# A change to a kernel

A Trainium2 kernel in raw Bass. Each change is traced through the code before it is run; then its result is given, and at the end why.

## The inputs

From the reference program:

~~~python
D_MODEL = 1024
BATCH = 1
SEQ = 256
DEPTH = 2
D_MIX = D_MODEL
GLA_HEADS = 4
GLA_DK = 64
GLA_DV = 128
GLA_QK = GLA_HEADS * GLA_DK
GLA_WIDTH = GLA_HEADS * GLA_DV
GLA_LOWRANK = 16
GLA_TAU = 16.0
GLA_CHUNK = 64
SSD_HEADS = 8
SSD_HEADDIM = 64
SSD_WIDTH = SSD_HEADS * SSD_HEADDIM
SSD_GROUPS = 2
SSD_STATE = 64
SSD_BC = SSD_GROUPS * SSD_STATE
SSD_CONV = 4
SSD_CONV_DIM = SSD_WIDTH + 2 * SSD_BC
SSD_CHUNK = 128
D_FF = 3584
N_EXPERTS = 8
TOP_K = 2
EPS = 1e-6
IN_SIZES = (GLA_QK, GLA_QK, GLA_WIDTH, GLA_WIDTH, GLA_LOWRANK,
            SSD_WIDTH, SSD_WIDTH, SSD_BC, SSD_BC, SSD_HEADS)
IN_SPLITS = [int(s) for s in np.cumsum(IN_SIZES)[:-1]]
D_IN_PROJ = int(sum(IN_SIZES))
DEPTH_2 = 1
GRID_W = 64
CTX_LEN = 256
N_MOD = 6
D_HY = 512
HY_ORDER = 2
HY_BANDS = 16
HY_EMB = 1 + 2 * HY_BANDS
HY_FFN = 64
HY_DECAY_TARGET = 1e-2
HY_FAST_PCT = 0.3
HY_SLOW_PCT = 1.5
NA_HEADS = 8
HEAD_DIM = 64
D_NA = NA_HEADS * HEAD_DIM
WIN_ROWS = 8
WIN_COLS = 16
ROPE_THETA = 10000.0
def setup_inputs(seed=0):
    out = dict(first_inputs(seed))
    for name, value in second_inputs(seed + 1).items():
        if name != "x":
            out[name + "_2"] = value
    return out
def setup_inputs(seed=0):
    import zlib
    import numpy as np
    out = dict(_drawn_inputs(seed))
    spreads = {}
    factors = {'gla_norm_w': 3.875,
     'conv_b': 3.036,
     'ssd_norm_w': 3.441,
     'norm1_g_2': 3.35,
     'b_in_2': 2.815,
     'hy_conv_b_2': 3.485,
     'hy_f1_b_2': 4.127,
     'hy_f2_b_2': 3.364,
     'hy_f3_b_2': 3.024,
     'hy_sin_freq_2': 6.095,
     'q_norm_g_2': 8.0,
     'k_norm_g_2': 22.097,
     'na_rpb_2': 64.0,
     'norm2_g_2': 8.0,
     'peer_u_2': 2.783}
    for name, (base, spread) in spreads.items():
        noise = np.random.default_rng([zlib.crc32(name.encode()), seed]).standard_normal(out[name].shape)
        drawn = base * np.exp(spread * noise) if base else spread * noise
        out[name] = jnp.asarray(drawn.astype(out[name].dtype))
    for name, factor in factors.items():
        out[name] = (out[name] * factor).astype(out[name].dtype)
    return out
~~~

## The kernel

This version passes the check below. Parts that the changes do not touch are left out, as marked.

~~~python
import math
from collections import deque
from contextlib import ExitStack
import numpy as np
import concourse.bass as bass
from concourse import mybir
ALU = mybir.AluOpType
ACT = mybir.ActivationFunctionType
AX = mybir.AxisListType
F32 = mybir.dt.float32
U32 = mybir.dt.uint32
BF16 = mybir.dt.bfloat16
I32 = mybir.dt.int32
F32R = mybir.dt.float32r
D = 1024
L = 256
EPS = 1e-6
SLOT = 4096
NSLOT = 5
ARENA = 22848
NPART = 10
NHIGH = 6
BIG = -3.0e38
def layout(items):
    at, out = 0, {}
    for name, n in items:
        out[name] = (at, n)
        at += n
    return out, at
NARROW = ([("c", 8), ("c2", 16)]
# ... lines 31 to 35 left out
WIDE = [("gla_a_w0", 256), ("gla_a_w1", 256), ("f1w", 64), ("f2w", 64), ("f3w", 64), ("bv", 512)]
PV, NPV = layout(NARROW + WIDE)
NNARROW = sum(n for _, n in NARROW)
CS, NCS = layout([("ident", 128), ("ones", 128), ("bones", 128), ("perm", 128), ("tri", 128), ("iota", 128),
                  ("iota16", 16), ("scan64", 256), ("scan128", 256), ("iota8", 8)])
MS, NMS = layout([("gla", 128), ("ssd", 128), ("col", 256)])
HC, NHC = layout([("C", 512), ("S", 512), ("CI", 512), ("SI", 512), ("dec", 1024), ("ropeC", 256),
# ... lines 43 to 46 left out
    def __getattr__(self, name):
        return self
    def __call__(self, *args, **kw):
        return self
    def __enter__(self):
        return self
    def __exit__(self, *args):
        return False
class Count:
    def __init__(self, sems):
        self.sems, self.at, self.counting = sems, {}, True
        self.restart()
    def restart(self):
        self.n = dict.fromkeys(self.sems, 0)
        self.stage(next(iter(self.sems)))
    def stage(self, name):
        self.name, self.sem = name, self.sems[name]
    def mark(self, inst, name=None):
        inst.then_inc(self.sem, 1)
        self.n[self.name] += 1
        if name is not None:
            self.at[name] = self.now
        return inst
    @property
    def now(self):
        return (self.sem, self.n[self.name])
    def __getitem__(self, name):
        return self.at.get(name, (self.sem, 1)) if self.counting else self.at[name]
class Psum:
    def __init__(self, banks):
        self.banks, self.emptied = banks, {}
        self.restart()
    def restart(self):
        self.n, self.held, self.bank, self.before = {}, {}, {}, {}
    def place(self, name, among=range(8)):
        n = self.n.get(among, 0)
        i, self.n[among] = among[n % len(among)], n + 1
        self.before[name], self.held[i], self.bank[name] = self.held.get(i), name, self.banks[i]
        return self.banks[i]
    def free(self, name):
        return self.emptied.get(self.before[name])
class Ring:
    def __init__(self, bufs, sems):
        self.bufs, self.sems, self.emptied, self.loaded, self.buf, self.slot = bufs, sems, {}, {}, {}, {}
        self.restart()
    def restart(self):
        self.n, self.order, self.held, self.before = 0, list(range(len(self.bufs))), {}, {}
        self.bytes = [0] * len(self.bufs)
    def place(self, name):
        s = self.order[self.n % len(self.order)]
        self.n += 1
        self.bytes[s] += 16
        self.before[name], self.held[s], self.buf[name], self.slot[name] = self.held.get(s), name, self.bufs[s], s
        self.loaded[name] = (self.sems[s], self.bytes[s])
        return self.bufs[s], self.sems[s]
    def free(self, name):
        return self.emptied.get(self.before[name])
STAGES = ("ada", "norm0", "mix0", "ffn0", "norm1", "mix1", "moe", "moe2", "second", "peer")
HALF = (4, 5, 6, 7)
WORK = (5, 6, 7)
ASIDE = (2, 3, 6, 7)
NOWN = 7
def row_places():
    turn, had, out = deque(range(NOWN + 4)), {}, []
    joins = {44: (NOWN + 4, NOWN + 5), 76: (NOWN + 6, NOWN + 7), 84: (NOWN + 8, NOWN + 9)}
    for i in range(256):
        turn.extendleft(joins.get(i, ()))
        b = turn.popleft()
        turn.append(b)
        out.append((b, had.get(b)))
        had[b] = i
    return out
ROWS = row_places()
NROWS = NOWN + 10
def program(nc, T):
    with ExitStack() as ctx:
        def sb(name, n, dt=F32):
            return ctx.enter_context(nc.sbuf_tensor(name, [128, n], dt))[:, :]
        def sem(name):
            return ctx.enter_context(nc.semaphore(name))
        P = Count({s: sem(f"pe_{s}") for s in STAGES})
        V = Count({s: sem(f"dve_{s}") for s in STAGES})
        A = Count({s: sem(f"act_{s}") for s in STAGES})
        G = Count({s: sem(f"pool_{s}") for s in STAGES})
        pv = sb("pv", NPV)
        cs = sb("cs", NCS)
        ms = sb("ms", NMS, U32)
        xT = sb("xT", 2048).rearrange("p (k t) -> p k t", k=8)
        mods = sb("mods", 4 * 48)
        small = sb("small", 32)
        accb = sb("accb", 1024)
        selb = sb("sel", 1024)
        with ExitStack() as stage:
            hflat = stage.enter_context(nc.sbuf_tensor("h", [128, 2048], F32))[:, :]
            slots = [stage.enter_context(nc.sbuf_tensor(f"ring{i}", [128, SLOT], F32))[:, :] for i in range(NSLOT)]
            arena = stage.enter_context(nc.sbuf_tensor("arena", [128, ARENA], F32))[:, :]
        hflat_r = sb("h_r", 2048, F32R)
        slots_r = [sb(f"ring_r{i}", SLOT, F32R) for i in range(NSLOT)]
        arena_r = sb("arena_r", ARENA, F32R)
        hT = hflat.rearrange("p (k t) -> p k t", k=8)
        hc = arena[:, ARENA - NHC:ARENA]
# ... lines 148 to 151 left out
        psum = ctx.enter_context(nc.psum_tensor("ps", [128, 4096], F32))[:, :]
        ps = Psum([psum[:, 512 * i:512 * i + 512] for i in range(8)])
        in_pv, in_x, in_cs, in_wide, in_sel, in_ms = [(sem(f"{n}_loaded"), 16) for n in
                                                      ("pv", "x", "cs", "wide", "sel", "ms")]
# ... lines 156 to 158 left out
        def pvc(name, i=0, n=1, rows=128):
            o = PV[name][0] + i
            return pv[0:rows, o:o + n]
        def cst(name, rows=128, cols=None):
            o, n = CS[name]
            return cs[0:rows, o:o + (cols or n)]
        def hcc(name, rows=128):
            o, n = HC[name]
            return hc[0:rows, o:o + n]
        def msk(name, n):
            return ms[:, MS[name][0]:MS[name][0] + n]
        def v4(x, k):
            return x.rearrange("p (k t) -> p k t", k=k)
        class Arena:
            def __init__(self, limit=ARENA):
                self.at, self.limit = 0, limit
            def __call__(self, n):
                a, self.at = self.at, self.at + n
                assert self.at <= self.limit, (self.at, self.limit)
                return arena[:, a:a + n]
# ... lines 179 to 183 left out
            def __init__(self, name, w, n, s, stride, ncond, bias, outs):
                self.name, self.w, self.n, self.s, self.stride = (name, n), w[n], n, s, stride
                self.ncond, self.bias, self.outs = ncond, bias, outs
# ... lines 187 to 224 left out
        def ffn_memory():
            buf, m = Arena(), Views()
            m.acts = [v4(buf(1024), 4) for _ in range(2)]
            m.sil = [buf(256) for _ in range(2)]
            return m
# ... lines 230 to 235 left out
            def both(n):
                o = buf.at
                buf(2 * n)
                return arena_r[:, o:o + n], arena_r[:, o + n:o + 2 * n]
# ... lines 240 to 287 left out
        def peer_memory():
# ... lines 289 to 303 left out
            m.scr = arena[:, buf.at:buf.at + 2312]
            m.own = [buf(2048) for _ in range(NOWN)]
            return m
        def row_count(i):
            return 16 * sum(b == ROWS[i][0] for b, _ in ROWS[:i + 1])
        def row_buffer(i):
            b, had = ROWS[i]
            if b < NOWN:
                return pr.own[b], P["rows", had] if had is not None else P["tokens", 0, 1]
            n, h = divmod(b - NOWN, 2)
            s = ring.slot["w_pq", n] if n < 4 else ring.slot["keys"]
            used = P["pq", 2 * n + 1] if n < 4 else P["pscore", 7]
            return slots[s][:, 2048 * h:2048 * h + 2048], P["rows", had] if had is not None else used
        mx, fm, mo, se2, pr = mixer_memory(), ffn_memory(), moe_memory(), second_memory(), peer_memory()
        def moe_units(turn):
            for i in range(57):
                if i < 56:
                    for w in ("mg", "mu"):
                        for h in range(2):
                            yield w, turn, i, h
                if i:
                    for h in range(2):
                        yield "md", turn, i - 1, h
        units = [u for turn in range(2) for u in moe_units(turn)]
        unit_at = {u: n for n, u in enumerate(units)}
        def cols_of(name, n=512):
            return v4(ring.buf[name][:, 0:8 * n], 8)
        def rows_of(name, n=4, cols=D):
            return v4(ring.buf[name][:, 0:n * cols], n)
        def acc(m):
            return ps.banks[m // 2][:, 256 * (m % 2):256 * (m % 2) + 256]
        def half(b, j):
            return b[:, 256 * j:256 * j + 256]
        def sp(e):
            def load(name, src, rows=128):
                base, loaded = ring.place(name)
                if ring.free(name):
                    e.wait_ge(*ring.free(name))
                e.dma_start(base[0:rows, 0:src.shape[1]], src).then_inc(loaded, 16)
            def load_ada(t):
                load(t.name, t.w)
# ... lines 345 to 369 left out
            def experts(turn):
                for unit in moe_units(turn):
                    w, _, i, h = unit
                    base, loaded = parts.place(unit)
                    if parts.free(unit):
                        e.wait_ge(*parts.free(unit))
                    elif unit_at[unit] % 2 == 0:
                        tile = ring.held[parts.slot[unit] // 2]
                        if tile in ring.emptied:
                            e.wait_ge(*ring.emptied[tile])
                    e.dma_start(base, T[{"mg": "moe_w_gate", "mu": "moe_w_up", "md": "moe_w_down"}[w]][i][
                        :, 2048 * h:2048 * h + 2048]).then_inc(loaded, 16)
# ... lines 382 to 416 left out
        def pe(e):
            def bank(name, among=range(8)):
                b = ps.place(name, among)
                if ps.free(name):
                    e.wait_ge(*ps.free(name))
                return b
            def summed(out, pairs):
                for i, (a, b) in enumerate(pairs):
                    last = e.matmul(out, a, b, start=(i == 0), stop=(i == len(pairs) - 1))
                return last
            def turned(b, ins):
                at = 0
                for x in ins:
                    k, m = x.shape
                    last = e.transpose(b[0:m, at:at + k], x, ident[0:k, 0:k])
                    at += k
                return last
            def arrived(name):
                e.wait_ge(*ring.loaded[name])
            def done(name):
                ring.emptied[name] = P.now
            def proj(tile, c0, nch, rhs, name, among=range(8)):
                for m0 in range(0, nch, 2):
                    b = bank((*name, m0 // 2), among)
                    for j in range(2):
                        c = c0 + 128 * (m0 + j)
                        last = summed(half(b, j), [(tile[:, k, c:c + 128], rhs[:, k, :]) for k in range(8)])
                    P.mark(last, (*name, m0 // 2))
            def ada_columns(t, among=range(8)):
                b = bank(t.name, among)
                e.wait_ge(*V["rows", t.name])
                for c in range(t.ncond):
                    for m in range(4):
                        last = e.matmul(b[:, 4 * c + m:4 * c + m + 1],
                                        accb[:, 512 * c + 128 * m:512 * c + 128 * m + 128], ones[:, 0:1],
                                        start=True, stop=True)
                P.mark(last, t.name)
            def norm(name, n=8):
                b = bank(name)
                e.wait_ge(*A[name, "squares"])
                P.mark(summed(b[:, 0:256], [(ones, sq_of[name][:, k, :]) for k in range(n)]), name)
# ... lines 458 to 478 left out
                def background():
                    if due:
                        ada_columns(due.pop())
                    if hidden:
                        due.append(hidden.pop(0))
# ... lines 484 to 624 left out
            def dense_ffn():
# ... lines 626 to 629 left out
                def background():
                    if due:
                        ada_columns(due.pop(), HALF)
                    if hidden:
                        due.append(hidden.pop(0))
                def down(f):
                    arrived(("down", f))
                    e.wait_ge(*V["act", f, 3])
                    tile = rows_of(("down", f))
                    for j in range(4):
                        for m in range(8):
                            last = e.matmul(acc(m), tile[:, j, 128 * m:128 * m + 128], fm.acts[f % 2][:, j, :],
                                            start=(f == 0 and j == 0 and m % 2 == 0), stop=(f == 6 and j == 3),
                                            skip_group_check=True)
                    P.mark(last, ("down", f))
                    done(("down", f))
                e.wait_ge(*A["hT", "norm2", 0])
                for f in range(7):
                    gate, up = cols_of(("gate", f)), cols_of(("up", f))
                    arrived(("gate", f))
                    arrived(("up", f))
                    for j in range(4):
                        b = bank(("gu", f, j), HALF)
                        c = slice(128 * j, 128 * j + 128)
                        summed(b[:, 0:256], [(gate[:, k, c], hT[:, k, :]) for k in range(8)])
                        P.mark(summed(b[:, 256:512], [(up[:, k, c], hT[:, k, :]) for k in range(8)]), ("gu", f, j))
                        if j == 1:
                            background()
# ... lines 658 to 666 left out
            def route():
# ... lines 668 to 671 left out
                for t in range(2):
                    last = summed(b[:, 8 * t:8 * t + 8],
                                  [(hT[:, k, 128 * t:128 * t + 128], m.rw[:, k, :]) for k in range(8)])
                P.mark(last, "router")
# ... lines 676 to 682 left out
                e.matmul(b[:, 0:8], cst("tri"), m.m8[:, 0:8], start=True, stop=True)
                summed(b[:, 8:16], [(ones, m.m8[:, 0:8]), (cst("tri"), m.m8[:, 8:16])])
                P.mark(summed(b[:, 16:24], [(ones, m.m8[:, 0:8]), (ones, m.m8[:, 8:16])]), "places")
            def experts(turn):
                m = mo
                def three(out, xs, ws, start, stop):
                    e.matmul(out, xs[0], ws[0], start=start, stop=False, skip_group_check=True)
                    e.matmul(out, xs[0], ws[1], start=False, stop=False, skip_group_check=True)
                    return e.matmul(out, xs[1], ws[0], start=False, stop=stop, skip_group_check=True)
                def prepare(x):
                    e.wait_ge(*A["htm"])
                    e.wait_ge(*V["onehot", turn, x])
                    for q in range(2):
                        b = bank(("xg", turn, x, q), WORK)
                        for c in range(4):
                            at = 128 * (4 * q + c)
                            last = summed(b[:, 128 * c:128 * c + 128],
                                          [(m.htm[:, t, at:at + 128], m.gath[x % 2][:, t, :]) for t in range(2)])
                        P.mark(last, ("xg", turn, x, q))
                    b = bank(("pw", turn, x), WORK)
                    P.mark(turned(b, [m.scat[x % 2][:, t, :] for t in range(2)]), ("pw", turn, x))
                def split(unit):
                    e.wait_ge(*V["low", unit])
                    return m.high[unit_at[unit] % NHIGH], m.low[parts.slot[unit]]
                def first(w, i):
                    x = i // 7
                    b = bank((w, turn, i), (0 if w == "mg" else 1,))
                    for h in range(2):
                        high, low = (v4(p, 4) for p in split((w, turn, i, h)))
                        for k in range(4):
                            xs = m.xgh[x % 2][:, 4 * h + k, :], m.xgl[x % 2][:, 4 * h + k, :]
                            last = three(b, xs, (high[:, k, :], low[:, k, :]), h == 0 and k == 0, h == 1 and k == 3)
                        P.mark(last, (w, turn, i, h))
                        parts.emptied[w, turn, i, h] = P.now
                def down(i):
# ... lines 718 to 722 left out
                    for h in range(2):
                        high, low = (v4(p, 2) for p in split(("md", turn, i, h)))
                        for j in range(2):
                            acts = m.ath[:, 2 * h + j, :], m.atl[:, 2 * h + j, :]
                            for n in range(2):
                                c = slice(512 * n, 512 * n + 512)
                                last = three(ps.banks[3 + n], acts, (high[:, j, c], low[:, j, c]),
                                             f == 0 and h == 0 and j == 0, f == 6 and h == 1 and j == 1)
                        P.mark(last, ("md", turn, i, h))
                        parts.emptied["md", turn, i, h] = P.now
                def combine(x, pairs):
                    e.wait_ge(*A["ysb", turn, x])
                    e.wait_ge(*V["pw", turn, x])
                    for p in pairs:
                        b = bank(("mout", turn, x, p), WORK)
                        for j in range(2):
                            c = 128 * (2 * p + j)
                            last = e.matmul(half(b, j), m.ysb[:, c:c + 128], m.pw[x % 2], start=True, stop=True)
                        P.mark(last, ("mout", turn, x, p))
                prepare(0)
                for i in range(56):
# ... lines 744 to 746 left out
                    first("mg", i)
                    if f == 1 and x:
                        combine(x - 1, (0, 1, 2))
                    first("mu", i)
                    if f == 1 and x:
                        combine(x - 1, (3,))
                    if i:
# ... lines 754 to 756 left out
                    P.mark(turned(b, [m.acts[i % 2][:, 128 * j:128 * j + 128] for j in range(4)]), ("mt", turn, i))
                    if f == 4 and x < 7:
                        prepare(x + 1)
                down(55)
# ... lines 761 to 783 left out
            def fill(n=1):
                for _ in range(min(n, len(pieces))):
                    pieces.pop(0)()
            def piece(c0, i, n, rhs, ready):
                def f():
                    if i == 0:
                        arrived(("w_in2", c0))
                    tile = cols_of(("w_in2", c0))
                    b = bank(("p2", c0, i))
                    e.wait_ge(*A[ready])
                    for j in range(2):
                        c = 128 * (2 * (i % 2) + j)
                        last = summed(half(b, j), [(tile[:, k, c:c + 128], rhs[:, k, :]) for k in range(8)])
                    P.mark(last, ("p2", c0, i))
                    if i == n - 1:
                        done(("w_in2", c0))
                return f
            def piece_tm(i, rhs, ready):
                def f():
                    if i == 0:
                        arrived(("w_in2", 2560))
                    tile = cols_of(("w_in2", 2560))
                    b = bank(("p2", 2560, i))
                    e.wait_ge(*A[ready])
                    t = i % 2
                    P.mark(summed(b, [(rhs[:, k, 128 * t:128 * t + 128], tile[:, k, :]) for k in range(8)]
                                    + [(ones[0:1, :], pvc("bv", 0, 512, rows=1))]), ("p2", 2560, i))
                    if i == 3:
                        done(("w_in2", 2560))
# ... lines 813 to 819 left out
            for i, (wname, rows) in enumerate((("f1w", 33), ("f2w", 64), ("f3w", 64))):
# ... lines 821 to 825 left out
                fill(1)
            arrived("f4")
            f4 = ring.buf["f4"]
            for o in range(2):
# ... lines 830 to 846 left out
                for k in range(2):
                    s = slice(128 * k, 128 * k + 128)
                    for what, mat, x in (("re", m.DC, 0), ("im", m.DS, 2)):
                        b = bank(("filter", o, k, what))
                        P.mark(summed(b, [(mat[:, t, s], m.fb[x + t]) for t in range(2)]), ("filter", o, k, what))
            for _ in range(3):
                fill(1)
            for o in range(2):
# ... lines 855 to 858 left out
                for k in range(2):
                    s = slice(128 * k, 128 * k + 128)
                    br = bank(("yre", o, k))
                    e.wait_ge(*V["ytm", o, 1])
                    P.mark(summed(br, [(m.DC[:, t, s], m.y_tm[t]) for t in range(2)]), ("yre", o, k))
                    bi = bank(("yim", o, k))
                    P.mark(summed(bi, [(m.DS[:, t, s], m.y_tm[t]) for t in range(2)]), ("yim", o, k))
                    fill(1)
                fill(1)
                e.wait_ge(*V["spectrum", o, 1])
                for c in range(4):
                    s = slice(128 * c, 128 * c + 128)
                    b = bank(("conv", o, c))
                    P.mark(summed(b[:, 0:256], [(m.yre[:, k, s], m.DCI[:, k, :]) for k in range(2)]
                                    + [(m.yim[:, k, s], m.DSI[:, k, :]) for k in range(2)]), ("conv", o, c))
            fill(len(pieces))
# ... lines 875 to 891 left out
            def scores(i):
                h, t = its[i]
                b = bank(("score", i))
                q = m.qn[:, h // 2, 128 * t:128 * t + 128]
                e.matmul(b[:, 0:256], q, m.kp[:, h, :], start=True, stop=True)
                P.mark(e.matmul(b[:, 256:512], q, m.kcp[:, h, :], start=True, stop=True), ("score", i))
            e.wait_ge(*V["kp"])
            e.wait_ge(*A["kcp"])
            for i in range(3):
                scores(i)
            for i, (h, t) in enumerate(its):
                b = bank(("turn", i))
                e.wait_ge(*V["scaled", i])
                P.mark(turned(b, [m.pt[i % 2][:, 128 * k:128 * k + 128] for k in range(4)]), ("turn", i))
                if i + 3 < len(its):
                    scores(i + 3)
                fill(1)
                b = bank(("attended", i))
                e.wait_ge(*A["turn", i])
                r = slice(64 * (h % 2), 64 * (h % 2) + 64)
                P.mark(summed(b[r, 0:128], [(m.vs[k][:, 64 * h:64 * h + 64], m.pt[i % 2][:, 128 * k:128 * k + 128])
                                              for k in range(4)]), ("attended", i))
            fill(len(pieces))
            for name, src in (("w_hy", m.zc), ("w_na", m.yna)):
                if name == "w_na":
                    e.wait_ge(*A["attended", 15])
                for n in range(2):
                    arrived((name, n))
                    tile = rows_of((name, n), 4, 512)
                    for p in range(2):
                        b = bank((name, n, p))
                        for j in range(2):
                            c = 128 * (2 * p + j)
                            last = summed(half(b, j), [(tile[:, k, c:c + 128], src[:, k, :]) for k in range(4)])
                        P.mark(last, (name, n, p))
                    done((name, n))
            e.wait_ge(*V["merged2"])
            for n in range(2):
                arrived(("w_out2", n))
                proj(cols_of(("w_out2", n)), 0, 4, m.gate, ("mix2", n))
                done(("w_out2", n))
            m = pr
            P.stage("peer")
            norm("norm_peer")
            def query(h):
                arrived(("w_pq", h // 2))
                e.wait_ge(*A["hT peer"])
                tile = cols_of(("w_pq", h // 2))
                b = bank(("pq", h), ASIDE)
                for q in range(2):
                    c = 256 * (h % 2) + 128 * q
                    last = summed(half(b, q), [(tile[:, k, c:c + 128], hT[:, k, :]) for k in range(8)])
                P.mark(last, ("pq", h))
                if h % 2:
                    done(("w_pq", h // 2))
            def key_scores(h):
                arrived("keys")
                e.wait_ge(*A["pq", h])
                b = bank(("pscore", h), ASIDE)
                for t in range(2):
                    for q in range(2):
                        at, g = 256 * t + 128 * q, 2 * h + q
                        last = e.matmul(b[:, at:at + 128], m.qt[h % 2][:, q, 128 * t:128 * t + 128],
                                        keys[:, 128 * g:128 * g + 128], start=True, stop=True)
                P.mark(last, ("pscore", h))
            def tokens(t):
                for q in range(2):
                    b = bank(("tokens", t, q), (4 + 2 * t + q,))
                    P.mark(turned(b, [hT[:, 4 * q + k, 128 * t:128 * t + 128] for k in range(4)]), ("tokens", t, q))
            keys = ring.buf["keys"]
            query(0)
            key_scores(0)
            query(1)
            key_scores(1)
            tokens(0)
            query(2)
            key_scores(2)
            for t in range(2):
                for q in range(2):
                    bank(("peer", t, q), (2 * t + q,))
                for n in range(32):
                    g = 32 * t + n
                    if t == 0 and n < 20 and n % 4 == 0:
                        query(n // 4 + 3)
                    if t == 0 and n < 20 and n % 4 == 2:
                        key_scores(n // 4 + 3)
                    if t == 0 and n == 20:
                        done("keys")
                        tokens(1)
                    e.wait_ge(*A["diag", g])
                    for j in range(4):
                        rows = row_buffer(4 * g + j)[0]
                        for c in range(8):
                            last = e.matmul(ps.banks[2 * t + c // 4][:, 128 * (c % 4):128 * (c % 4) + 128],
                                            rows[:, 1024 + 128 * c:1152 + 128 * c], m.diag[g % 2][:, j, :],
                                            start=(n == 0 and j == 0 and c % 4 == 0), stop=(n == 31 and j == 3),
                                            skip_group_check=True)
                        P.mark(last, ("rows", 4 * g + j))
        def dve(e):
            def v(inst, name=None):
                V.mark(inst, name)
                e.wait_ge(*V.now)
            def emptied(name):
                ps.emptied[name] = V.now
            def taken(name):
                e.wait_ge(*P[name])
                return ps.bank[name]
            def rstd(name, src, scale, out):
                v(e.tensor_scalar(out, src, scale, EPS, ALU.mult, ALU.add))
                emptied(name)
                v(e.reciprocal(out, out), ("rstd", name))
            def norm(name, src, g, sc, dst, scratch):
                r, gs = scratch[:, 2048:2304], scratch[:, 2304:2312]
                rstd(name, taken(name)[:, 0:256], 1.0 / D, r)
                e.wait_ge(*A["root", name])
                if sc is None:
                    v(e.tensor_copy(gs, g))
                else:
                    v(e.scalar_tensor_tensor(gs, sc, 1.0, g, ALU.add, ALU.mult))
                for k in range(8):
                    v(e.scalar_tensor_tensor(dst[:, k, :], src[:, k, :], gs[:, k:k + 1], r, ALU.mult, ALU.mult),
                      ("scaled", name, k))
            def residual(src, gate, m):
                v(e.scalar_tensor_tensor(xT[:, m, :], src, gate[:, m:m + 1], xT[:, m, :], ALU.mult, ALU.add))
            acc_readers = []
            def ada_rows(t):
                tile = cols_of(t.name)
                e.wait_ge(*ring.loaded[t.name])
                if acc_readers:
                    e.wait_ge(*P[acc_readers.pop()])
                for c in range(t.ncond):
                    a = accb[:, 512 * c:512 * c + 512]
                    v(e.tensor_scalar(a, tile[:, 0, :], t.s[:, c:c + 1], None, ALU.mult))
                    for k in range(1, 8):
                        i = t.stride * k + c
# ... lines 1027 to 1030 left out
            def ada_add(t):
                b = taken(t.name)
                for c in range(t.ncond):
                    v(e.tensor_tensor(t.outs[c][:, 4 * t.n:4 * t.n + 4], b[:, 4 * c:4 * c + 4],
                                      pvc(t.bias, 4 * t.n, 4), ALU.add))
                emptied(t.name)
# ... lines 1037 to 1043 left out
            def mixer(l):
# ... lines 1045 to 1047 left out
                def background():
                    if due:
                        ada_add(due.pop())
                    if hidden:
                        due.append(hidden.pop(0))
                        ada_rows(due[0])
# ... lines 1054 to 1060 left out
                for c in range(2):
                    v(e.tensor_scalar(m.la[:, c, :], half(b, c), pvc(f"gla_a_b{l}", c), None, ALU.add), ("la", l))
                emptied(("la", l))
                background()
# ... lines 1065 to 1206 left out
            def dense_ffn():
                V.stage("ffn0")
                hidden, due = list(behind["ffn0"]), []
                def background():
                    if due:
                        ada_add(due.pop())
                    if hidden:
                        due.append(hidden.pop(0))
                        ada_rows(due[0])
                e.wait_ge(*A["silu c2"])
                for f in range(7):
                    if f > 1:
                        e.wait_ge(*P["down", f - 2])
                    for j in range(4):
                        e.wait_ge(*A["sil", f, j])
                        v(e.tensor_tensor(fm.acts[f % 2][:, j, :], fm.sil[j % 2], ps.bank["gu", f, j][:, 256:512],
                                          ALU.mult), ("act", f, j))
                        emptied(("gu", f, j))
# ... lines 1225 to 1243 left out
                    def col(x, i):
                        return x[:, i:i + 1]
# ... lines 1246 to 1271 left out
                def onehots(x):
                    if x > 1:
                        e.wait_ge(*P["pw", turn, x - 2])
                    for t in range(2):
                        at = slice(8 * t + x, 8 * t + x + 1)
                        v(e.tensor_scalar(m.gath[x % 2][:, t, :], cst("iota"), m.pos[:, at], None, ALU.is_equal))
                        v(e.tensor_scalar(m.scat[x % 2][:, t, :], cst("iota"), m.pos[:, at], m.g8[:, at],
                                          ALU.is_equal, ALU.mult), ("onehot", turn, x))
                def gathered(x):
                    for q in range(2):
                        c = slice(4 * q, 4 * q + 4)
                        e.wait_ge(*A["xg", turn, x, q])
                        v(e.tensor_tensor(m.xgl[x % 2][:, c, :], v4(ps.bank["xg", turn, x, q], 4),
                                          m.xgh[x % 2][:, c, :].bitcast(F32), ALU.subtract), ("xg low", turn, x))
                        emptied(("xg", turn, x, q))
                    v(e.tensor_copy(m.pw[x % 2], taken(("pw", turn, x))[:, 0:256]), ("pw", turn, x))
                    emptied(("pw", turn, x))
                def low(w, i, h):
                    unit = (w, turn, i, h)
                    e.wait_ge(*A["high", unit])
                    v(e.tensor_tensor(m.low[parts.slot[unit]], parts.buf[unit],
                                      m.high[unit_at[unit] % NHIGH].bitcast(F32), ALU.subtract), ("low", unit))
                def act_low(i):
                    e.wait_ge(*A["act high", turn, i])
                    v(e.tensor_tensor(m.atl, v4(ps.bank["mt", turn, i], 4), m.ath.bitcast(F32), ALU.subtract),
                      ("act low", turn, i))
                    emptied(("mt", turn, i))
                def combined(x):
                    for p in range(4):
                        b = taken(("mout", turn, x, p))
                        for j in range(2):
                            residual(half(b, j), mod[1][:, 40:48], 2 * p + j)
                        emptied(("mout", turn, x, p))
# ... lines 1305 to 1442 left out
            def peak(i):
                h, t = its[i]
                s = m.sc[i % 2]
                e.wait_ge(*A["context score", i])
                v(e.scalar_tensor_tensor(m.tmpb, ps.bank["score", i][:, 0:256], 0.125, biasv[:, t, h, :], ALU.mult,
                                         ALU.add))
                emptied(("score", i))
                v(e.copy_predicated(s[:, 0:256], msk("col", 256), m.tmpb))
                v(e.tensor_reduce(m.st[:, 4 * (i % 2):4 * (i % 2) + 1], s, AX.X, ALU.max, negate=True), ("peak", i))
            def scaled(i):
                p_, c3 = m.pt[i % 2], 4 * (i % 2)
                e.wait_ge(*A["weights", i])
                v(e.reciprocal(m.st[:, c3 + 2:c3 + 3], m.st[:, c3 + 1:c3 + 2]))
                v(e.tensor_scalar(p_, p_, m.st[:, c3 + 2:c3 + 3], None, ALU.mult), ("scaled", i))
# ... lines 1457 to 1487 left out
            def top16(vals, out_v, out_i):
                v(e.max(out_v[:, 0:8], vals))
                v(e.max_index(out_i[:, 0:8], out_v[:, 0:8], vals))
                v(e.match_replace(vals, out_v[:, 0:8], vals, BIG))
                v(e.max(out_v[:, 8:16], vals))
                v(e.max_index(out_i[:, 8:16], out_v[:, 8:16], vals))
# ... lines 1494 to 1517 left out
            def gates(t, h):
                gate = m.gate[t][:, 16 * h:16 * h + 16]
                e.wait_ge(*A["gates", t, h])
                v(e.tensor_reduce(m.sm[:, 0:1], gate, AX.X, ALU.add))
                v(e.reciprocal(m.sm[:, 1:2], m.sm[:, 0:1]))
                v(e.tensor_scalar(gate, gate, m.sm[:, 1:2], None, ALU.mult))
            def coefficients(g):
                t, at = g // 32, 4 * (g % 32)
                e.wait_ge(*A["gelu", g])
                v(e.tensor_tensor(m.coef[:, 4 * g:4 * g + 4], m.coef[:, 4 * g:4 * g + 4], m.gate[t][:, at:at + 4],
                                  ALU.mult), ("coef", g))
            def sums(t):
                e.wait_ge(*P["rows", 128 * t + 127])
                c = slice(128 * t, 128 * t + 128)
                for k in range(8):
                    b = ps.banks[2 * t + k // 4][:, 128 * (k % 4):128 * (k % 4) + 128]
                    v(e.scalar_tensor_tensor(xT[:, k, c], b, mod[2][:, 40 + k:41 + k], xT[:, k, c], ALU.mult, ALU.add))
# ... lines 1535 to 1560 left out
        def act(e):
            def a(out, src, func, name=None, **kw):
                A.mark(e.activation(out, src, func, **kw), name)
                e.wait_ge(*A.now)
            def emptied(name):
                ps.emptied[name] = A.now
            def taken(name):
                e.wait_ge(*P[name])
                return ps.bank[name]
            def root(name, out):
                e.wait_ge(*V["rstd", name])
                a(out, out, ACT.Sqrt, ("root", name))
            def norm(name, src, sh, dst, scratch, done):
                a(v4(scratch[:, 0:2048], 8), src, ACT.Square, (name, "squares"))
                root(name, scratch[:, 2048:2304])
                if sh is not None:
                    for k in range(8):
                        e.wait_ge(*V["scaled", name, k])
                        a(dst[:, k, :], dst[:, k, :], ACT.Identity, done, bias=sh[:, k:k + 1])
# ... lines 1580 to 1648 left out
            def dense_ffn():
                A.stage("ffn0")
                for f in range(7):
                    for j in range(4):
                        b = taken(("gu", f, j))
                        if j > 1:
                            e.wait_ge(*V["act", f, j - 2])
                        elif f:
                            e.wait_ge(*V["act", f - 1, j + 2])
                        a(fm.sil[j % 2], b[:, 0:256], ACT.Silu, ("sil", f, j))
            def route():
                m = mo
                A.stage("moe")
                for t in range(2):
                    for q in range(2):
                        a(m.htm[:, t, 512 * q:512 * q + 512], taken(("htm", t, q)), ACT.Copy, "htm")
                        emptied(("htm", t, q))
                for t in range(2):
                    e.wait_ge(*V["margin", t])
                    a(m.sm[:, 4 * t + 1:4 * t + 2], m.sm[:, 4 * t:4 * t + 1], ACT.Exp, ("margin", t))
            def experts(turn):
                m = mo
                def gathered(x):
                    for q in range(2):
                        b = taken(("xg", turn, x, q))
                        if q == 0 and x > 1:
                            e.wait_ge(*P["mu", turn, 7 * (x - 2) + 6, 1])
                        a(m.xgh[x % 2][:, 4 * q:4 * q + 4, :], v4(b, 4), ACT.Copy, ("xg", turn, x, q))
                def high(w, i, h):
                    unit = (w, turn, i, h)
                    n = unit_at[unit]
                    e.wait_ge(*parts.loaded[unit])
                    if n >= NHIGH:
                        e.wait_ge(*P[units[n - NHIGH]])
                    a(m.high[n % NHIGH], parts.buf[unit], ACT.Copy, ("high", unit))
                def act_high(i):
                    b = taken(("mt", turn, i))
                    if i:
                        e.wait_ge(*P["md", turn, i - 1, 1])
                    a(m.ath, v4(b, 4), ACT.Copy, ("act high", turn, i))
                def down(x):
                    e.wait_ge(*P["md", turn, 7 * x + 6, 1])
                    if x:
                        e.wait_ge(*P["mout", turn, x - 1, 3])
                    for n in range(2):
                        a(m.ysb[:, 512 * n:512 * n + 512], ps.bank["my", turn, x, n], ACT.Copy, ("ysb", turn, x))
                        emptied(("my", turn, x, n))
                gathered(0)
# ... lines 1697 to 1699 left out
                for i in range(56):
# ... lines 1701 to 1703 left out
                    high("mu", i, 1)
                    if f == 5 and x < 7:
                        gathered(x + 1)
                    if i:
# ... lines 1708 to 1710 left out
                    if i > 1:
                        e.wait_ge(*P["mt", turn, i - 2])
                    a(m.acts[i % 2], ps.bank["mg", turn, i], ACT.Silu, ("msil", turn, i))
                    emptied(("mg", turn, i))
                    if i < 55:
                        high("mg", i + 1, 0)
                        high("mg", i + 1, 1)
                        high("mu", i + 1, 0)
                    if f == 0 and x:
                        down(x - 1)
                high("md", 55, 0)
# ... lines 1722 to 1753 left out
            def fill():
                if pieces:
                    pieces.pop(0)()
            def biased(c0, i, dst, col):
                def f():
                    b = taken(("p2", c0, i))
                    for j in range(2):
                        k = 2 * (i % 2) + j
                        a(dst[:, k, :], half(b, j), ACT.Identity, ("p2", c0, i), bias=pvc("b_in", col + k))
                    emptied(("p2", c0, i))
                return f
            def values(i, dst):
                def f():
                    a(dst[:, i % 2, :], taken(("p2", 2560, i)), ACT.Copy)
                    emptied(("p2", 2560, i))
                return f
# ... lines 1770 to 1806 left out
            def context_score(i):
                a(m.sc[i % 2][:, 256:512], taken(("score", i))[:, 256:512], ACT.Copy, ("context score", i), scale=0.125)
            def weights(i):
                c3 = 4 * (i % 2)
                e.wait_ge(*V["peak", i])
                if i > 1:
                    e.wait_ge(*P["attended", i - 2])
                a(m.pt[i % 2], m.sc[i % 2], ACT.Exp, ("weights", i), bias=m.st[:, c3:c3 + 1],
                  accum_out=m.st[:, c3 + 1:c3 + 2])
# ... lines 1816 to 1824 left out
                if i + 2 < 16:
                    context_score(i + 2)
                fill()
                r = slice(64 * (h % 2), 64 * (h % 2) + 64)
                a(m.yna[r, h // 2, 128 * t:128 * t + 128], taken(("attended", i))[r, 0:128], ACT.Copy, ("attended", i))
                emptied(("attended", i))
            while pieces:
                fill()
            a(m.filt, m.filt, ACT.Sigmoid, "sigmoid")
            m = pr
            A.stage("peer")
            e.wait_ge(*V["x", "second"])
            norm("norm_peer", xT, mod[2][:, 24:32], hT, m.scr, "hT peer")
            def query(h):
                b = taken(("pq", h))
                if h > 1:
                    e.wait_ge(*P["pscore", h - 2])
                a(m.qt[h % 2], v4(b, 2), ACT.Copy, ("pq", h))
                emptied(("pq", h))
            def key_scores(h):
                b = taken(("pscore", h))
                a(m.sbufs[:, h], b.rearrange("p (t q n) -> p t q n", t=2, q=2), ACT.Copy, ("pscore", h))
                emptied(("pscore", h))
            def exp_gates(t, h):
                gate = m.gate[t][:, 16 * h:16 * h + 16]
                e.wait_ge(*V["margins", t, h])
                a(gate, gate, ACT.Exp, ("gates", t, h))
            def gelu(g):
                e.wait_ge(*V["dots", g])
                a(m.coef[:, 4 * g:4 * g + 4], m.dots[:, 4 * g:4 * g + 4], ACT.Gelu, ("gelu", g))
            def diagonals(g):
                e.wait_ge(*V["coef", g])
                if g > 1:
                    e.wait_ge(*P["rows", 4 * g - 5])
                for j in range(4):
                    a(m.diag[g % 2][:, j, :], ident, ACT.Copy, ("diag", g), scale=m.coef[:, 4 * g + j:4 * g + j + 1])
            for h in range(3):
                query(h)
                key_scores(h)
            exp_gates(0, 0)
            exp_gates(0, 1)
            for g in range(64):
                if g < 20 and g % 4 == 0:
                    query(g // 4 + 3)
                if g < 20 and g % 4 == 2:
                    key_scores(g // 4 + 3)
                if g % 4 == 1 and 5 <= g < 60:
                    exp_gates(*divmod(g // 4 + 1, 8))
                gelu(g)
                diagonals(g)
        def pool(e):
            def g(inst, name=None):
                G.mark(inst, name)
                e.wait_ge(*G.now)
            m = mx
            for l in range(2):
                G.stage(f"mix{l}")
                e.wait_ge(*A["hT", "norm1", l])
                for z in (m.xbc[:, :, 0:3], m.kep, m.ktp, m.attm, m.spad):
                    g(e.memset(z, 0.0), ("zero", l))
                e.wait_ge(*V["ktail", l])
                g(e.memset(m.bpad, 0.0))
                e.wait_ge(*V["ktp", l])
                g(e.memset(m.s1, 0.0))
                e.wait_ge(*P["g", l, 1])
                g(e.memset(m.gm, 0.0), ("zero2", l))
            m = se2
            G.stage("second")
            e.wait_ge(*V["first done"])
            g(e.memset(m.zh[:, :, 0:1], 0.0))
            g(e.memset(m.zh[:, :, 257:258], 0.0), "zh")
            e.wait_ge(*P["hyena done"])
            e.wait_ge(*V["hyena done"])
            g(e.memset(m.kp, 0.0), "kp zero")
            g(e.memset(m.kcp, 0.0), "kcp zero")
            m = pr
            G.stage("peer")
            for i in range(256):
                t, n = divmod(i, 128)
                if n % 16 == 0:
                    e.wait_ge(*V["index", t, n // 16])
                base, freed = row_buffer(i)
                e.wait_ge(*freed)
                e.indirect_dma_start(base, None, T["uv"], bass.IndirectOffsetOnAxis(
                    m.index[t][:, n:n + 1], 0)).then_inc(row_sems[ROWS[i][0]], 16)
        for x in (P, V, A, G, ps, ring, parts):
            x.restart()
        for engine in (sp, pe, dve, act, pool):
            engine(Tally())
        for x in (P, V, A, G, ps, ring, parts):
            x.restart()
        for x in (P, V, A, G):
# ... lines 1917 to 1923 left out
def constants():
    f = np.float32
    cs = np.zeros((128, NCS), f)
    def put(dst, table, name, x):
        o, n = table[name]
        dst[:x.shape[0], o:o + n] = x
# ... lines 1930 to 1936 left out
    put(cs, CS, "iota", np.tile(np.arange(128, dtype=f), (128, 1)))
    put(cs, CS, "iota16", np.tile(np.arange(16, dtype=f), (128, 1)))
    put(cs, CS, "iota8", np.tile(np.arange(8, dtype=f), (128, 1)))
    t = np.arange(256)
    put(cs, CS, "scan64", np.tile((t % 64 != 0).astype(f), (128, 1)))
    put(cs, CS, "scan128", np.tile((t % 128 != 0).astype(f), (128, 1)))
# ... lines 1943 to 1949 left out
    put(ms, MS, "col", np.tile(cm, (2, 4)).astype(np.uint32))
# ... lines 1951 to 1970 left out
def kernel(**x):
# ... lines 1972 to 1977 left out
    def vec(name, v):
        v = v.reshape(-1)
        o, n = PV[name]
        pv[:, o:o + n] = v.reshape(n, 128).T
    def rows(name, m):
        o, n = PV[name]
        pv[:m.shape[0], o:o + n] = m
# ... lines 1985 to 2022 left out
    def cols(w, n=512):
        k, m = w.shape
        return w.reshape(k // 128, 128, m // n, n).transpose(2, 1, 0, 3).reshape(m // n, 128, k // 128 * n)
    def downs(w):
        return w.reshape(-1, 4, 128, 1024).transpose(0, 2, 1, 3).reshape(-1, 128, 4096)
    arrays = {
# ... lines 2029 to 2035 left out
        "w_hy": cols(x["w_hy_out_2"][0]), "w_na": cols(x["w_na_out_2"][0]), "w_out2": cols(x["w_out_2"][0]),
        "w_pq": cols(x["peer_w_q_2"][0]),
        "keysT": x["peer_keys_2"][0].transpose(3, 0, 1, 2).reshape(128, 2048),
        "uv": np.concatenate([x["peer_u_2"][0], x["peer_v_2"][0]], axis=1), "bias": bias,
# ... lines 2040 to 2049 left out
    for name, a in arrays.items():
        a = np.ascontiguousarray(a)
        ins[f"in_{name}"] = a
        T[name] = nc.dram_tensor(f"in_{name}", a.shape, mybir.dt.from_np(a.dtype), kind="ExternalInput").ap()
    T["out"] = nc.dram_tensor("out_x", (1024, 256), F32, kind="ExternalOutput").ap()
# ... lines 2055 to 2058 left out
~~~

## The check

Each version is built for the chip and then run in the instruction-level simulator with its race detector on. The run must end, and the outputs must be finite and agree with the reference within bounds. A version can fail by a data race, a semaphore race, a deadlock, NaN or inf, wrong values, a read of memory that it has not written, or a refusal by the build. The simulator fills memory that was never written with NaN and refuses most reads of bytes that still belong to an earlier tile.

## Change 1, to the kernel above

~~~diff
--- before.py
+++ after.py
@@ -108,7 +108,7 @@
 NOWN = 7
 def row_places():
     turn, had, out = deque(range(NOWN + 4)), {}, []
-    joins = {44: (NOWN + 4, NOWN + 5), 76: (NOWN + 6, NOWN + 7), 84: (NOWN + 8, NOWN + 9)}
+    joins = {60: (NOWN + 4, NOWN + 5), 92: (NOWN + 6, NOWN + 7), 96: (NOWN + 8, NOWN + 9)}
     for i in range(256):
         turn.extendleft(joins.get(i, ()))
         b = turn.popleft()
@@ -933,17 +933,20 @@
             m = pr
             P.stage("peer")
             norm("norm_peer")
-            def query(h):
-                arrived(("w_pq", h // 2))
-                e.wait_ge(*A["hT peer"])
+            def query(h, quarters=range(4)):
                 tile = cols_of(("w_pq", h // 2))
-                b = bank(("pq", h), ASIDE)
-                for q in range(2):
-                    c = 256 * (h % 2) + 128 * q
-                    last = summed(half(b, q), [(tile[:, k, c:c + 128], hT[:, k, :]) for k in range(8)])
-                P.mark(last, ("pq", h))
-                if h % 2:
-                    done(("w_pq", h // 2))
+                for i in quarters:
+                    if i == 0:
+                        arrived(("w_pq", h // 2))
+                        e.wait_ge(*A["hT peer"])
+                        bank(("pq", h), ASIDE)
+                    c, out = 256 * (h % 2) + 128 * (i // 2), half(ps.bank["pq", h], i // 2)
+                    for k in range(4 * (i % 2), 4 * (i % 2) + 4):
+                        last = e.matmul(out, tile[:, k, c:c + 128], hT[:, k, :], start=(k == 0), stop=(k == 7))
+                if i == 3:
+                    P.mark(last, ("pq", h))
+                    if h % 2:
+                        done(("w_pq", h // 2))
             def key_scores(h):
                 arrived("keys")
                 e.wait_ge(*A["pq", h])
@@ -971,10 +974,8 @@
                     bank(("peer", t, q), (2 * t + q,))
                 for n in range(32):
                     g = 32 * t + n
-                    if t == 0 and n < 20 and n % 4 == 0:
-                        query(n // 4 + 3)
-                    if t == 0 and n < 20 and n % 4 == 2:
-                        key_scores(n // 4 + 3)
+                    if t == 0 and n < 20:
+                        query(n // 4 + 3, (n % 4,))
                     if t == 0 and n == 20:
                         done("keys")
                         tokens(1)
@@ -987,6 +988,8 @@
                                             start=(n == 0 and j == 0 and c % 4 == 0), stop=(n == 31 and j == 3),
                                             skip_group_check=True)
                         P.mark(last, ("rows", 4 * g + j))
+                    if t == 0 and n < 20 and n % 4 == 3:
+                        key_scores(n // 4 + 3)
         def dve(e):
             def v(inst, name=None):
                 V.mark(inst, name)
@@ -1864,10 +1867,10 @@
             exp_gates(0, 0)
             exp_gates(0, 1)
             for g in range(64):
-                if g < 20 and g % 4 == 0:
+                if g < 20 and g % 4 == 3:
                     query(g // 4 + 3)
-                if g < 20 and g % 4 == 2:
-                    key_scores(g // 4 + 3)
+                if g < 24 and g % 4 == 0 and g:
+                    key_scores(g // 4 + 2)
                 if g % 4 == 1 and 5 <= g < 60:
                     exp_gates(*divmod(g // 4 + 1, 8))
                 gelu(g)
~~~

### Trace

1. The diff, hunk by hunk.
   - `row_places`: the `joins` keys move from 44/76/84 to 60/92/96. This shifts when buffers 11–12, 13–14 and 15–16 (halves of the slots of `w_pq` 2, `w_pq` 3 and `keys`) enter the rotation of row buffers.
   - PE `query(h, quarters)`: the 16 matmuls into the bank of `("pq", h)` are split into four quarters of four. `P.mark` and `done` come only when `i == 3`.
   - PE loop: for n < 20 at t = 0, one quarter of query `n // 4 + 3` is issued per group, in place of a whole query at n % 4 == 0. The `key_scores` call at n % 4 == 2 goes.
   - PE loop end: `key_scores(n // 4 + 3)` comes after the row matmuls at n % 4 == 3.
   - ACT loop: `query` moves to g % 4 == 3, and `key_scores` to g = 4, 8, 12, 16, 20 with `g // 4 + 2`.

2. Arithmetic of the split query. i = 0 covers k 0..3 of half 0, i = 1 covers k 4..7 of half 0, and i = 2 and 3 do the same for half 1. `start=(k == 0)` falls on i = 0 and i = 2, `stop=(k == 7)` on i = 1 and i = 3. The start at i = 2 clears the has_written bits of the whole bank, as the Trainium skill states in its PSUM page, but not the data. Half 0 is already complete by then and takes no further matmul, so its sums stand. Column `c = 256 * (h % 2) + 128 * (i // 2)` matches the old `128 * q`. With the default `range(4)`, i ends at 3 and the mark is made. Values are unchanged.

3. Does anything else write the bank of an open query? Placement order in `ASIDE` stays pq, pscore, pq, pscore, so pq and pscore keep their old banks. Between the quarters only row matmuls run, into `ps.banks[0]` and `[1]` for t = 0. `key_scores` comes after i == 3. `tokens(1)` at n = 20 takes banks 6 and 7, after all the queries. Nothing shares the open bank. `ps.bank["pq", h]` is set by `bank(...)` at i == 0 before the later quarters read it.

4. ACT against PE for the moved calls. At g = 3 ACT runs `query(3)`: `taken(("pq", 3))` needs PE's quarter 3 at n = 3, which precedes PE's `e.wait_ge(*A["diag", 3])`. At g = 4 ACT's `key_scores(3)` needs the PE call at the end of n = 3, which needs diag 3 (already issued by ACT) and `A["pq", 3]`. The last trip: `query(7)` at g = 19, `key_scores(7)` at g = 20, PE's at the end of n = 19, then `tokens(1)`. Indices 3..7 agree on both sides, and these two engines alone make no cycle.

5. Who else waits for a `P["pq", h]` mark that is now later? Pool does, through `row_buffer`: `used = P["pq", 2 * n + 1] if n < 4 else P["pscore", 7]`, with `n, h = divmod(b - NOWN, 2)` and `NOWN = 7`.
   - Buffers 11–12 give n = 2: row 60 waits for pq 5, marked at PE n = 11, before rows 44–47 are consumed. Reaching there needs diag 10, hence rows up to 44, all issued earlier. This one is satisfiable.
   - Buffers 13–14: row 92 waits for pq 7, marked at PE n = 19. That needs diag 18, rows up to 76. Satisfiable.
   - Buffers 15–16: row 96 waits for pscore 7, at the end of PE n = 19, which needs diag 19 and rows up to 80. Satisfiable.

6. The initial rotation also holds buffers of the ring: `turn = deque(range(NOWN + 4))` is 0..10. Run by hand: each trip pops the left and appends it, so i = 0..10 take b = 0..10, all with `had` None. The joins start at 60 and do not touch these.
   - Rows 7 and 8: b = 7, 8, n = 0, wait for pq 1, which is issued before the loop.
   - Rows 9 and 10: b = 9, 10, so b − 7 = 2, 3 and n = 1. They wait for `P["pq", 3]`.
   
   When is pq 3 marked? Queries 0, 1 and 2 are whole and precede the loop. Query 3 is `query(n // 4 + 3, (n % 4,))` for n = 0, 1, 2, 3, and its mark falls at n = 3.

7. Can PE reach n = 3 without row 9?
   - PE n = 0: quarter 0, wait for diag 0, rows 0–3.
   - PE n = 1: quarter 1, wait for diag 1, rows 4–7.
   - PE n = 2: quarter 2, then `e.wait_ge(*A["diag", g])` with g = 2.
   
   ACT's `diagonals(2)` waits for `V["coef", 2]`. DVE's `coefficients(2)` waits for `A["gelu", 2]`, and `gelu(2)` waits for `V["dots", 2]`. Group 2 is rows 4·2..4·2+3 = 8, 9, 10, 11, as PE's `row_buffer(4 * g + j)` shows. The dots of group 2 need the loaded contents of rows 9 and 10.
   
   Pool issues rows in order. At i = 9 it executes `e.wait_ge(*freed)` with freed = P["pq", 3], before `indirect_dma_start`. So row 9 is never fetched until PE passes n = 2, and PE does not pass n = 2 until row 9 is fetched.

8. Could some line open this cycle? In the old order the whole of query 3 was issued at n = 0, ahead of any diag wait, so row 9 was released early. That position is what was removed. The DVE lines that wait on `row_sems` before the dots are left out; but `V["dots", 2]` must follow the arrival of rows 9 and 10, since the dots are taken from them, and `row_count` gives the count for such a wait. Could the count be met early? No: buffer 9's semaphore gets its first 16 only from row 9's DMA, and `row_count(9)` = 16. Could P reach the count of pq 3 by other marks? Its target includes the marks of rows 0..11, which precede it in PE order, and PE stops before rows 8–11.

9. The cycle is therefore Pool row 9 → PE pq 3 → PE n = 2 diag → ACT gelu 2 → DVE dots 2 → Pool row 9. It holds on every schedule. Nothing found earlier gives a race or a wrong value before it; the moved joins and the split accumulation hold. The forecast is that the kernel stops in the peer stage with all these engines waiting.

Verdict before the run: it deadlocks (chance of passing: 3 in 100).

### Result

The version deadlocked.

~~~text
DeadlockException: Deadlock detected!
simulate(): machine quiescent with 43 timeline(s) still parked — deadlock:
  core 0 I-15181: parked on SemWait { wait: SyncWait { sync_type: semaphore, id: 129, ant_name: Some("act_peer"), wait_mode: sem_ge_imm, wait_value: Some(33), wait_reg: None }, receive_overhead_ns: 29 }
  core 0 I-1610: parked on SemWait { wait: SyncWait { sync_type: semaphore, id: 119, ant_name: Some("dve_peer"), wait_mode: sem_ge_imm, wait_value: Some(859), wait_reg: None }, receive_overhead_ns: 0 }
  core 0 I-23459: parked on SemWait { wait: SyncWait { sync_type: semaphore, id: 170, ant_name: Some("rows9_gathered"), wait_mode: sem_ge_imm, wait_value: Some(16), wait_reg: None }, receive_overhead_ns: 7 }
[cut]
~~~

## Trying a fix

Steps 6, 7 and 9 already name this cycle. DVE's likely dots wait is `rows9_gathered` at 16. PE's `act_peer` 33 is the last mark of diag 2: 10 + 6 + 2 + 3 * 5. The `dve_peer` 859, the last DVE mark, holds SP before the output is stored. Buffers 9 and 10 must join after row 12.

~~~diff
--- before.py
+++ after.py
@@ -108,6 +108,7 @@
 NOWN = 7
 def row_places():
-    turn, had, out = deque(range(NOWN + 4)), {}, []
-    joins = {60: (NOWN + 4, NOWN + 5), 92: (NOWN + 6, NOWN + 7), 96: (NOWN + 8, NOWN + 9)}
+    turn, had, out = deque(range(NOWN + 2)), {}, []
+    joins = {28: (NOWN + 2, NOWN + 3), 60: (NOWN + 4, NOWN + 5), 92: (NOWN + 6, NOWN + 7),
+             96: (NOWN + 8, NOWN + 9)}
     for i in range(256):
         turn.extendleft(joins.get(i, ()))
~~~

Rows 9 and 10 now reuse buffers 0 and 1 after the PE marks of rows 0 and 1. Buffers 10 and 9 first serve rows 28 and 29; pq 3 needs only rows up to 12. Nine buffers still cover a group of four, and `ROWS` feeds every printed count. The remaining risk is a left-out DVE wait for the later pscore 3 ahead of coef 3, a second cycle; the gate order on ACT makes that unlikely. Chance of passing: 82 in 100.

The patched version passed the check.

The patched version passed, so no second cycle over pscore 3 showed; the DVE order that the forecast weighed is a guess at left-out lines. It was not run on a chip. The patch cures the fault and keeps the queries split into quarters. It gives up two buffers of read-ahead until row 28. "Buffers 9 and 10 must join after row 12" holds only while pq 3 is marked at n = 3.

## Why change 1 failed

The rule comes from the code: the release that a row waits for must not need that row itself or any row that Pool issues behind it. Before the change, `query(n // 4 + 3)` ran whole at n = 0, ahead of every diag wait, and that protected the first use of buffers 9 and 10. A chip would hang too (not run); the Trainium skill lists unsatisfiable semaphore waits as a cause of hangs.

The trace in hindsight. The forecast was right. Step 7 decided it, resting on step 6's placement of row 9 in buffer 9. Step 8 leaned on left-out DVE lines for the wait before the dots; the parked wait on `rows9_gathered` bears it out. Step 5's orders for the later buffers recount correctly. The failing run stopped before reaching them; the patched version keeps those three joins and ran through them.

To carry over. When work that releases a buffer is split across loop trips, find the first in-order consumer of that release and check that the final piece is issued before any wait that needs the data of that consumer or of anything queued in order behind it.
